# A change to a kernel

A Trainium2 kernel in Tile for eight cores. Each change is traced through the code before it is run; then its result is given, and at the end why.

## The inputs

From the reference program:

~~~python
D_MODEL = 2048
BATCH = 1
SEQ = 256
DEPTH = 1
N_ATTN_HEADS = 8
HEAD_DIM = 128
D_ATTN = N_ATTN_HEADS * HEAD_DIM
D_CONV = D_MODEL - D_ATTN
D_MIX = D_ATTN + D_CONV
D_IN = 3 * D_ATTN + 2 * D_CONV
DILATED_BRANCHES = ((128, 1), (512, 4), (2048, 16))
BLK = 128
CONV_WIDTH = 31
D_FF = ((-(-8 * D_MODEL // 3) + 255) // 256) * 256
D_PLE = 256
EPS = 1e-6
kernel_name = "hymba_dilated_attn_conformer_conv_hybrid"
_drawn_inputs = setup_float32
def setup_float32(seed: int = 0) -> dict:
    key = jax.random.key(0)
    ks = jax.random.split(key, 20)
    def nrm(k, shape, scale):
        return jax.random.normal(k, shape, jnp.float32) * scale
    def gain(k, n):
        return 1.0 + 0.02 * jax.random.normal(k, (DEPTH, n), jnp.float32)
    return {
        "x": nrm(ks[0], (BATCH, SEQ, D_MODEL), 1.0),
        "p": nrm(ks[1], (DEPTH, BATCH, SEQ, D_PLE), 1.0),
        "g_mix": gain(ks[2], D_MODEL),
        "w_in": nrm(ks[3], (DEPTH, D_MODEL, D_IN), D_MODEL ** -0.5),
        "w_dw": nrm(ks[4], (DEPTH, CONV_WIDTH, 1, D_CONV), CONV_WIDTH ** -0.5),
        "b_dw": nrm(ks[5], (DEPTH, D_CONV), 0.02),
        "g_conv_ln": gain(ks[6], D_CONV),
        "b_conv_ln": nrm(ks[7], (DEPTH, D_CONV), 0.02),
        "w_out": nrm(ks[8], (DEPTH, D_MIX, D_MODEL), D_MIX ** -0.5),
        "g_ffn": gain(ks[9], D_MODEL),
        "w_gate": nrm(ks[10], (DEPTH, D_MODEL, D_FF), D_MODEL ** -0.5),
        "w_up": nrm(ks[11], (DEPTH, D_MODEL, D_FF), D_MODEL ** -0.5),
        "w_down": nrm(ks[12], (DEPTH, D_FF, D_MODEL), D_FF ** -0.5),
        "g_ple": gain(ks[13], D_MODEL),
        "w_pgate": nrm(ks[14], (DEPTH, D_MODEL, D_MODEL), D_MODEL ** -0.5),
        "b_pgate": nrm(ks[15], (DEPTH, D_MODEL), 0.02),
        "w_ple": nrm(ks[16], (DEPTH, D_PLE, D_MODEL), D_PLE ** -0.5),
        "g_final": 1.0 + 0.02 * jax.random.normal(ks[17], (D_MODEL,), jnp.float32),
    }
def setup_float32(seed=0):
    import zlib
    import numpy as np
    out = dict(_drawn_inputs(seed))
    spreads = {}
    factors = {'g_mix': 5.547,
     'b_dw': 10.19,
     'g_conv_ln': 18.975,
     'b_conv_ln': 19.963,
     'g_ffn': 4.358,
     'g_ple': 64.0,
     'b_pgate': 64.0,
     'g_final': 8.0}
    for name, (base, spread) in spreads.items():
        noise = np.random.default_rng([zlib.crc32(name.encode()), seed]).standard_normal(out[name].shape)
        drawn = base * np.exp(spread * noise) if base else spread * noise
        out[name] = __import__('jax').numpy.asarray(drawn.astype(out[name].dtype))
    for name, factor in factors.items():
        out[name] = (out[name] * factor).astype(out[name].dtype)
    return out
def setup_inputs():
    return {k: jnp.asarray(v).astype(jnp.bfloat16) for k, v in setup_float32(0).items()}
~~~

## The kernel

This version passes the check below.

~~~python
import numpy as np
import concourse.bass as bass
from concourse import mybir
from concourse.replica_groups import get_hbm_peer
AX = ("core_a", "core_b", "hbm")
AXD = ("hbm", "core_a", "core_b")
BLK = [(r % 2) * 4 + r // 2 for r in range(8)]
BF = mybir.dt.bfloat16
F32 = mybir.dt.float32
ALU = mybir.AluOpType
ACT = mybir.ActivationFunctionType
D = 2048
EPS = 1e-6
RD = float(D) ** -0.5
W = 31
GROUPS = [list(range(8))]
def input_shard_spec():
    return {
        "x": (None, None, "hbm"),
        "g_mix": (None, "hbm"),
        "w_in": (None, "hbm", None),
        "w_dw": (None, None, None, AX),
        "b_dw": (None, AX),
        "g_conv_ln": (None, AX),
        "b_conv_ln": (None, AX),
        "w_out": (None, None, AXD),
        "g_ffn": (None, AXD),
        "w_gate": (None, None, AX),
        "w_up": (None, None, AX),
        "w_down": (None, AX, None),
        "g_ple": (None, AXD),
        "w_pgate": (None, None, AXD),
        "b_pgate": (None, AXD),
        "w_ple": (None, None, AXD),
        "g_final": (AXD,),
    }
def _mask_bias():
    q = np.arange(128)[:, None]
    def logcnt(dist):
        ok = dist >= 0
        cnt = (
            (ok & (dist <= 128)).astype(np.float64)
            + (ok & (dist % 4 == 0))
            + (ok & (dist % 16 == 0))
        )
        return np.where(cnt > 0, np.log(np.maximum(cnt, 1.0)), -1e30)
    diag = logcnt(q - np.arange(128)[None, :])
    prev = logcnt(q + 128 - np.arange(128)[None, :])
    return -np.concatenate([prev, diag], axis=1).astype(np.float32)
def kernel(tc, ins, outs):
    nc = tc.nc
    E = mybir.EngineType
    mask_dram = nc.inline_tensor(_mask_bias(), name="attn_mask_bias")
    with (
        tc.sbuf_pool(name="sb", bufs=1) as sb,
        tc.psum_pool(name="ps", bufs=1) as ps,
    ):
        _body(tc, nc, ins, outs, sb, ps, mask_dram, E)
def _body(tc, nc, ins, outs, sb, ps, mask_dram, E):
    out = outs[0][0]
    def T(name, shape, dt=BF, **kw):
        return sb.tile(shape, dt, name=name, **kw)
    cnt = [0]
    def bank(n, shape, dt=F32):
        cnt[0] += 1
        return ps.tile(shape, dt, name=f"ps{cnt[0]}", tag=f"b{n}")
    dep_sync = lambda: mybir.DependencyInfo(
        mybir.DependencyClass.Sync, mybir.DependencyReason.DATA
    )
    def after(inst, *befores):
        for b in befores:
            if b is not None:
                tc.add_manual_dep(inst.ins, b.ins.name, dep_sync(), reason="order")
        return inst
    r_ss = T("r_ss", [128, 2], F32)
    r_z = [T(f"r_z{i}", [128, 256], F32) for i in range(5)]
    r_st = [T(f"r_st{h}", [128, 8, 3], F32) for h in range(2)]
    r_at = [T(f"r_at{h}", [128, 8, 128]) for h in range(2)]
    r_cv = [T(f"r_cv{h}", [128, 8, 128]) for h in range(2)]
    r_h1 = [[T(f"r_h10{ct}", [128, 8, 128]) for ct in range(2)], T("r_h11", [128, 8, 2, 128])]
    r_s1 = [T(f"r_s1{h}", [128, 8], F32) for h in range(2)]
    r_dn = [[T(f"r_dn{h}{ct}", [128, 8, 128]) for ct in range(2)] for h in range(2)]
    r_h2 = [[T(f"r_h2{h}{ct}", [128, 8, 128]) for ct in range(2)] for h in range(2)]
    r_s2 = [T(f"r_s2{h}", [128, 8], F32) for h in range(2)]
    r_h3 = [T("r_h30", [128, 8, 256]), T("r_h31", [128, 2, 8, 128])]
    r_s3 = [T(f"r_s3{h}", [128, 8], F32) for h in range(2)]
    shared = [r_ss, *r_z, *r_st, *r_at, *r_cv, *r_h1[0], r_h1[1], *r_s1, *r_dn[0], *r_dn[1], *r_h2[0], *r_h2[1], *r_s2, *r_h3, *r_s3]
    with (
        tc.manual_schedule(),
        tc.collective(
            replica_groups=GROUPS,
            shared_outs=[t[:] for t in shared],
            sems=len(shared) + 2,
        ) as cc,
    ):
        sem_of = {id(t): s for t, s in zip(shared, cc.sems)}
        pair_done = cc.sems[len(shared)]
        h3_sem = cc.sems[len(shared) + 1]
        pair_srcs = []
        def send(dst, src):
            d = dst[:]
            if len(d.shape) == 4:
                d = d.rearrange("p r a b -> p r (a b)")
            elif len(d.shape) == 2:
                d = d.unsqueeze(2)
            s = src
            if len(s.shape) == 3:
                s = s.rearrange("p a b -> p (a b)")
            inc = cc.remote_dma_broadcast_einops(
                d, s, remote_sem=sem_of[id(dst)], repeat="R p f -> S p R f"
            )
            cc.wait_inc(sem_of[id(dst)], inc, acquire=[dst[:]])
            return cc.last_trigger
        def exchange(dst, src):
            inc = cc.remote_dma_broadcast_einops(
                dst[:], src, remote_sem=sem_of[id(dst)], rearrange="R P S F -> S P R F"
            )
            cc.wait_inc(sem_of[id(dst)], inc, acquire=[dst[:]])
            return cc.last_trigger
        def pair_send(dst, src):
            for arm in tc.SwitchCoreId([E.Pool], n=128):
                peer = get_hbm_peer(arm.pa)
                tr = cc.remote_dma(
                    dst[:], src, remote_sem=sem_of[id(dst)], pid=peer.peer_pid,
                    routing_id=peer.peer_routing_id, dma_engine_mask=peer.peer_dma_mask, local_sem=pair_done,
                )
            pair_srcs.append(src)
            cc.wait_inc(sem_of[id(dst)], 16, acquire=[dst[:]])
        spin = T("spin", [128, 512])
        nc.vector.memset(spin[:], 0.0)
        def warm_pe(n, b=6):
            pw = bank(b, [128, 512])
            for _ in range(n):
                nc.tensor.matmul(pw[:], lhsT=spin[:, 0:128], rhs=spin[:], start=True, stop=True)
        warm_pe(5)
        xs = T("xs", [128, 2, 1024], tag="s4")
        xv = ins["x"][0].rearrange("(h p) d -> p h d", p=128)
        vt0 = T("vt0", [8, 128])
        vtA = T("vtA", [32, 128])
        vtB = T("vtB", [6, 128])
        nc.scalar.dma_start(out=vt0[:], in_=ins["g_mix"][0].rearrange("(c p) -> c p", p=128))
        nc.scalar.dma_start(out=vtA[0:31, :], in_=ins["w_dw"][0, :, 0, :])
        nc.scalar.dma_start(out=vtA[31:32, :], in_=ins["b_dw"][:, :])
        warm = T("warm", [128, 2], F32)
        nc.vector.memset(warm[:, 0:1], 0.0)
        nc.scalar.activation(out=warm[:, 1:2], in_=warm[:, 0:1], func=ACT.Tanh)
        for h in range(2):
            nc.sync.dma_start(out=xs[:, h, :], in_=xv[:, h, :])
        idb = T("idb", [128, 128])
        idf = T("idf", [128, 128], F32)
        onesf = T("onesf", [128, 128], F32)
        onesb = T("onesb", [128, 1])
        cst = T("cst", [128, 2], F32)
        mhalf = T("mhalf", [128, 2], F32)
        eps8 = T("eps8", [128, 3], F32)
        nc.gpsimd.memset(idb[:], 0.0)
        nc.gpsimd.affine_select(
            out=idb[:], in_=idb[:], compare_op=ALU.not_equal, fill=1.0, base=0,
            pattern=[[-1, 128]], channel_multiplier=1,
        )
        nc.gpsimd.dma_start(out=vtB[0:1, :], in_=ins["g_conv_ln"][:, :])
        nc.gpsimd.dma_start(out=vtB[1:2, :], in_=ins["b_conv_ln"][:, :])
        nc.gpsimd.dma_start(out=vtB[2:4, :], in_=ins["g_ffn"][0].rearrange("(c p) -> c p", p=128))
        nc.gpsimd.dma_start(out=vtB[4:6, :], in_=ins["g_ple"][0].rearrange("(c p) -> c p", p=128))
        nc.vector.tensor_copy(idf[:], idb[:])
        nc.vector.memset(onesf[:], 1.0)
        nc.vector.memset(onesb[:], 1.0)
        nc.vector.memset(mhalf[:], -0.5)
        nc.vector.memset(eps8[:, 0:2], 0.0)
        nc.vector.memset(eps8[:, 2:3], EPS / 8)
        nc.vector.memset(cst[:, 0:1], 1.0 / 1024)
        nc.vector.memset(cst[:, 1:2], -1.0 / 1024)
        dve_pid = nc.vector.partition_id()
        dve_own, dve_opp = dve_pid % 2, (dve_pid + 1) % 2
        up = T("up", [128, 30 + 256])
        nc.gpsimd.memset(up[:, 0:30], 0.0)
        pid = nc.sync.partition_id()
        win = T("win", [128, 8, 1280], tag="sw")
        wv = ins["w_in"][0].rearrange("(c p) n -> p c n", p=128)
        def load_win(j, *gate):
            for c in (0, 4):
                d = nc.sync.dma_start(
                    out=win[:, c : c + 4, j * 256 : (j + 1) * 256],
                    in_=wv[:, c : c + 4, bass.ds(pid // 2 * 256 + 1024 * j, 256)],
                )
                after(d, *gate)
        mask = T("mask", [128, 256], F32, tag="t6")
        pp = T("pp", [128, 2, 256], tag="g1")
        wple = T("wple", [128, 2, 256], tag="g2")
        xr = T("xr", [128, 2, 256])
        wo = T("wo", [128, 16, 256], tag="s7")
        wov = ins["w_out"][0].rearrange("(c p) n -> p c n", p=128)
        load_win(3)
        load_win(4)
        gm = T("gm", [128, 8], F32)
        hw = T("hw", [128, W], F32)
        hg = T("hg", [128, 2], F32)
        vec = T("vec", [128, 38], F32)
        ptg = bank(4, [128, 8], BF)
        nc.tensor.transpose(ptg[:], vt0[:], idb[0:8, 0:8])
        nc.vector.tensor_copy(gm[:], ptg[:])
        wdw = vec[:, 0:31]
        bdw, glnv, blnv = vec[:, 31:32], vec[:, 32:33], vec[:, 33:34]
        gffn, gple = vec[:, 34:36], vec[:, 36:38]
        ptv = bank(5, [128, 32], BF)
        def late_vec():
            ptw = bank(4, [128, 6], BF)
            nc.tensor.transpose(ptw[:], vtB[:], idb[0:6, 0:6])
            nc.vector.tensor_copy(vec[:, 32:38], ptw[:])
            nc.vector.tensor_scalar(out=hg[:], in0=vec[:, 32:34], scalar1=0.5, scalar2=None, op0=ALU.mult)
        ss = T("ss", [128, 2], F32)
        junk = T("junk", [128, 1024], tag="s3")
        xT = T("xT", [128, 8, 256], tag="s5")
        tmp0 = T("tmp0", [128, 2], F32)
        rx = T("rx", [128, 2], F32)
        rrow = T("rrow", [128, 256], F32, tag="t7")
        dg = T("dg", [128, 256], F32, tag="t3")
        diag = T("diag", [128, W, 128], tag="s6")
        def rstd_from(dst, ms):
            nc.gpsimd.tensor_tensor(out=dst, in0=ms, in1=mhalf[:, 0 : dst.shape[1]], op=ALU.pow)
        def row_bcast(ps_ap, cols, dgt):
            for j, c in enumerate(cols):
                nc.vector.tensor_scalar(out=dgt[:, j * 128 : (j + 1) * 128], in0=idf[:], scalar1=c, scalar2=None, op0=ALU.mult)
            nc.tensor.matmul(ps_ap, lhsT=onesf[:], rhs=dgt[:, 0 : 128 * len(cols)], start=True, stop=True)
        def diag_dve(ks):
            for k in ks:
                nc.vector.tensor_scalar(out=diag[:, k, :], in0=idb[:], scalar1=hw[:, k : k + 1], scalar2=None, op0=ALU.mult)
        def diag_pool(ks):
            for k in ks:
                nc.gpsimd.tensor_scalar(out=diag[:, k, :], in0=idb[:], scalar1=hw[:, k : k + 1], scalar2=None, op0=ALU.mult)
        def diag_act(ks):
            for k in ks:
                nc.scalar.activation(out=diag[:, k, :], in_=idb[:], func=ACT.Copy, scale=hw[:, k : k + 1])
        op_ss = None
        for h in range(2):
            op_ss = nc.scalar.activation(out=junk[:], in_=xs[:, h, :], func=ACT.Square, scale=RD, accum_out=ss[:, h : h + 1])
            for c4 in (0, 4):
                pt = bank(h * 2 + c4 // 4, [128, 4, 128], BF)
                for c in range(4):
                    nc.tensor.transpose(pt[:, c, :], xs[:, h, (c4 + c) * 128 : (c4 + c + 1) * 128], idb[:])
                nc.vector.tensor_tensor(
                    out=xT[:, c4 : c4 + 4, h * 128 : (h + 1) * 128], in0=pt[:],
                    in1=gm[:, c4 : c4 + 4].unsqueeze(2).to_broadcast([128, 4, 128]), op=ALU.mult,
                )
            if h == 0:
                nc.tensor.transpose(ptv[:], vtA[:], idb[0:32, 0:32])
        pair_send(r_ss, ss[:])
        act_opp = (nc.scalar.partition_id() + 1) % 2
        load_win(0, op_ss)
        load_win(1)
        nc.scalar.activation(out=hw[:], in_=ptv[:, 0:31], func=ACT.Copy, scale=0.5)
        nc.scalar.copy(out=vec[:, 31:32], in_=ptv[:, 31:32])
        diag_dve(range(0, 2))
        nc.vector.scalar_tensor_tensor(out=tmp0[:], in0=ss[:], scalar=EPS, in1=r_ss[:], op0=ALU.add, op1=ALU.add)
        rstd_from(rx[:], tmp0[:])
        diag_pool((28, 29, 30))
        diag_act(range(16, 21))
        diag_dve(range(2, 6))
        for j in range(2):
            nc.vector.tensor_scalar(out=dg[:, j * 128 : (j + 1) * 128], in0=idf[:], scalar1=rx[:, j : j + 1], scalar2=None, op0=ALU.mult)
        diag_dve(range(6, 11))
        def z_mm(z, j, ks=range(16)):
            for i in ks:
                b, c = i // 4 % 2, i // 8 * 4 + i % 4
                nc.tensor.matmul(
                    z[:, b, :], lhsT=win[:, c, j * 256 + b * 128 : j * 256 + (b + 1) * 128], rhs=xT[:, c, :],
                    start=i == 0, stop=c == 7, skip_group_check=True,
                )
        def blk(z, b):
            return z[:, bass.ds(b, 1), :].rearrange("p a b -> p (a b)")
        zs = [T(f"zs{i}", [128, 256], F32) for i in range(5)]
        uc = [T(f"uc{h}", [128, 2, 128], F32) for h in range(2)]
        st = [T(f"st{h}", [128, 3], F32) for h in range(2)]
        tots = [T(f"tots{h}", [128, 3], F32) for h in range(2)]
        lns = [T(f"lns{h}", [128, 2], F32) for h in range(2)]
        dgl = [T(f"dgl{h}", [128, 256], F32, tag=f"t{4 + h}") for h in range(2)]
        yc = [T(f"yc{h}", [128, 3, 128], F32) for h in range(2)]
        co = [T(f"co{h}", [128, 128]) for h in range(2)]
        def conv(h, ks=range(W), pc=None):
            pc = pc or bank(h, [128, 128])
            for k in ks:
                nc.tensor.matmul(pc[:], lhsT=diag[:, k, :], rhs=up[:, h * 128 + k : h * 128 + k + 128], start=k == 0, stop=k == W - 1)
            return pc
        def conv_ev(h, pc):
            nc.vector.tensor_scalar(out=uc[h][:, 0, :], in0=pc[:], scalar1=bdw, scalar2=None, op0=ALU.add)
            nc.vector.tensor_tensor(out=uc[h][:, 1, :], in0=uc[h][:, 0, :], in1=uc[h][:, 0, :], op=ALU.mult)
        def conv_stats(h):
            pst = bank(4 + h, [128, 3])
            nc.tensor.matmul(pst[:, 0:2], lhsT=uc[h][:, 0, :], rhs=cst[:], start=True, stop=True)
            nc.tensor.matmul(pst[:, 2:3], lhsT=uc[h][:, 1, :], rhs=cst[:, 0:1], start=True, stop=True)
            op = nc.vector.tensor_tensor(out=st[h][:], in0=pst[:], in1=eps8[:], op=ALU.add)
            send(r_st[h], st[h][:])
            return op
        def ln_a(h, mid=None):
            t, L = tots[h], lns[h]
            nc.vector.tensor_reduce(
                out=t[:], in_=r_st[h][:].rearrange("p r f -> p f r"), axis=mybir.AxisListType.X, op=ALU.add
            )
            if mid is not None:
                mid()
            nc.vector.scalar_tensor_tensor(
                out=L[:, 0:1], in0=t[:, 0:1], scalar=t[:, 1:2], in1=t[:, 2:3], op0=ALU.mult, op1=ALU.add
            )
            rstd_from(L[:, 1:2], L[:, 0:1])
            nc.vector.tensor_scalar(out=dgl[h][:, 0:128], in0=idf[:], scalar1=t[:, 0:1], scalar2=None, op0=ALU.mult)
        def ln_mean(h):
            plm = bank(0 + h, [128, 128])
            nc.tensor.matmul(plm[:], lhsT=onesf[:], rhs=dgl[h][:, 0:128], start=True, stop=True)
            return plm
        def ln_y(h, plm):
            nc.vector.tensor_tensor(out=yc[h][:, 0, :], in0=uc[h][:, 0, :], in1=plm[:], op=ALU.subtract)
        def ln_d(h):
            nc.scalar.activation(out=dgl[h][:, 128:256], in_=idf[:], func=ACT.Copy, scale=lns[h][:, 1:2])
        def ln_b(h):
            d2 = dgl[h][:, 128:256]
            plr = bank(4 + h, [128, 128])
            nc.tensor.matmul(plr[:], lhsT=onesf[:], rhs=d2, start=True, stop=True)
            return plr
        def ln_c(h, plr, pre=None, mid=None):
            y = yc[h]
            nc.vector.tensor_tensor(out=y[:, 1, :], in0=y[:, 0, :], in1=plr[:], op=ALU.mult)
            nc.scalar.activation(out=y[:, 2, :], in_=y[:, 1, :], func=ACT.Tanh, scale=hg[:, 0:1], bias=hg[:, 1:2])
            if pre is not None:
                pre()
            nc.vector.tensor_scalar(
                out=y[:, 0, :], in0=y[:, 1, :], scalar1=hg[:, 0:1], scalar2=hg[:, 1:2], op0=ALU.mult, op1=ALU.add
            )
            if mid is not None:
                mid()
            op = nc.vector.scalar_tensor_tensor(
                out=co[h][:], in0=y[:, 2, :], scalar=1.0, in1=y[:, 0, :], op0=ALU.add, op1=ALU.mult
            )
            send(r_cv[h], co[h][:])
            return op
        wgu_ = [None] * 8
        wgv = ins["w_gate"][0].rearrange("(c p) n -> p c n", p=128)
        wuv = ins["w_up"][0].rearrange("(c p) n -> p c n", p=128)
        def wgu(k, a, b):
            return wgu_[k // 2][:, k % 2, a:b]
        def load_gu(i, *gate):
            kp, o = i // 2, i % 2
            if o == 0:
                wgu_[kp] = T(f"wgu{kp}", [128, 2, 1472], tag=f"s{kp}")
            ks = slice(2 * BLK[kp], 2 * BLK[kp] + 2)
            d = nc.sync.dma_start(out=wgu_[kp][:, :, o * 768 : o * 768 + 704], in_=(wgv, wuv)[o][:, ks, :])
            after(d, *gate)
        def gu_pad(kp):
            nc.gpsimd.tensor_copy(wgu_[kp][:, :, 704:768], wgu_[kp][:, :, 1408:1472])
        def load_wo(q, *gate):
            after(nc.sync.dma_start(out=wo[:, q * 4 : q * 4 + 4, :], in_=wov[:, q * 4 : q * 4 + 4, :]), *gate)
        cvs = T("cvs", [128, 256], F32, tag="t1")
        cgs = T("cgs", [128, 256], F32, tag="t0")
        tg = T("tg", [128, 256], F32, tag="t2")
        zcv = bank(6, [128, 2, 256])
        z_mm(zcv, 3)
        nc.scalar.copy(out=zs[0][:], in_=blk(zcv, act_opp))
        pair_send(r_z[0], zs[0][:])
        diag_act(range(21, 28))
        zcg = bank(7, [128, 2, 256])
        z_mm(zcg, 4, range(8))
        pr = bank(5, [128, 256])
        nc.tensor.matmul(pr[:], lhsT=onesf[:], rhs=dg[:], start=True, stop=True)
        nc.vector.tensor_copy(rrow[:], pr[:])
        late_vec()
        z_mm(zcg, 4, range(8, 16))
        diag_dve(range(11, 16))
        op_cg = nc.vector.tensor_tensor(out=zs[1][:], in0=blk(zcg, dve_opp), in1=rrow[:], op=ALU.mult)
        pair_send(r_z[1], zs[1][:])
        nc.vector.tensor_tensor(out=cgs[:], in0=blk(zcg, dve_own), in1=rrow[:], op=ALU.mult)
        load_win(2, op_cg)
        nc.sync.dma_start(out=mask[:], in_=mask_dram[:, :])
        nc.vector.tensor_tensor(out=cvs[:], in0=blk(zcv, dve_own), in1=r_z[0][:], op=ALU.add)
        nc.vector.tensor_tensor(out=cvs[:], in0=cvs[:], in1=rrow[:], op=ALU.mult)
        zq = bank(2, [128, 2, 256])
        z_mm(zq, 0)
        for h in range(2):
            sl = slice(h * 128, (h + 1) * 128)
            nc.vector.tensor_tensor(out=cgs[:, sl], in0=cgs[:, sl], in1=r_z[1][:, sl], op=ALU.add)
            nc.scalar.activation(out=tg[:, sl], in_=cgs[:, sl], func=ACT.Tanh, scale=0.5)
        for h in range(2):
            sl = slice(h * 128, (h + 1) * 128)
            nc.vector.scalar_tensor_tensor(
                out=up[:, 30 + h * 128 : 30 + (h + 1) * 128], in0=tg[:, sl], scalar=1.0, in1=cvs[:, sl],
                op0=ALU.add, op1=ALU.mult,
            )
        qT = T("qT", [128, 256])
        kT = T("kT", [128, 256])
        op_q = nc.scalar.copy(out=zs[2][:], in_=blk(zq, act_opp))
        pair_send(r_z[2], zs[2][:])
        load_wo(0, op_q)
        load_wo(1)
        load_wo(2)
        load_wo(3)
        zk = bank(3, [128, 2, 256])
        z_mm(zk, 1, range(0, 8))
        pc0 = conv(0)
        conv_ev(0, pc0)
        z_mm(zk, 1, range(8, 16))
        op_k = nc.vector.tensor_tensor(out=zs[3][:], in0=blk(zk, dve_opp), in1=rrow[:], op=ALU.mult)
        pair_send(r_z[3], zs[3][:])
        ks = T("ks", [128, 256], F32)
        nc.vector.tensor_tensor(out=ks[:], in0=blk(zk, dve_own), in1=rrow[:], op=ALU.mult)
        vv = [T(f"vv{h}", [128, 128]) for h in range(2)]
        zv = bank(6, [128, 2, 2, 128])
        def zv_mm(h, ks=range(8)):
            for c in ks:
                nc.tensor.matmul(
                    zv[:, h, :, :].rearrange("p a b -> p (a b)"), lhsT=xT[:, c, h * 128 : (h + 1) * 128],
                    rhs=win[:, c, 512:768], start=c == 0, stop=c == 7,
                )
        zv_mm(0, range(0, 2))
        op_st = [conv_stats(0)]
        nc.vector.tensor_tensor(out=qT[:], in0=blk(zq, dve_own), in1=r_z[2][:], op=ALU.add)
        nc.vector.scalar_tensor_tensor(out=qT[:], in0=qT[:], scalar=-(128.0**-0.5), in1=rrow[:], op0=ALU.mult, op1=ALU.mult)
        after(nc.sync.dma_start(out=xr[:], in_=xv[:, :, bass.ds(pid // 2 * 256, 256)]), op_st[0])
        load_gu(0, op_k)
        zv_mm(0, range(2, 8))
        nc.vector.tensor_tensor(out=kT[:], in0=ks[:], in1=r_z[3][:], op=ALU.add)
        ln_a(0)
        zv_mm(1)
        for h in range(2):
            op_v = nc.scalar.activation(
                out=zs[4][:, h * 128 : (h + 1) * 128], in_=zv[:, h, bass.ds(act_opp, 1), :].rearrange("p a d -> p (a d)"),
                func=ACT.Copy, scale=rx[:, h : h + 1],
            )
        pair_send(r_z[4], zs[4][:])
        load_gu(1, op_v)
        load_gu(2)
        sA = bank(2, [128, 128])
        sB = bank(3, [128, 256])
        nc.tensor.matmul(sA[:], lhsT=qT[:, 0:128], rhs=kT[:, 0:128], start=True, stop=True)
        nc.tensor.matmul(sB[:], lhsT=qT[:, 128:256], rhs=kT[:, :], start=True, stop=True)
        sm = [T("smA", [128, 128], F32, tag="g4"), T("smB", [128, 256], F32, tag="g0")]
        pe_ = [T("peA", [128, 128]), T("peB", [128, 256])]
        pn = [T("pnA", [128, 128]), T("pnB", [128, 256])]
        nmx, den, rden = (T(n, [128, 2], F32) for n in ("nmx", "den", "rden"))
        def softmax_a(h):
            mk = mask[:, 128:256] if h == 0 else mask[:, :]
            nc.vector.tensor_tensor_reduce(
                out=sm[h][:], in0=(sA, sB)[h][:], in1=mk, scale=1.0, scalar=3.0e38,
                op0=ALU.add, op1=ALU.min, accum_out=nmx[:, h : h + 1],
            )
            nc.scalar.activation(
                out=pe_[h][:], in_=sm[h][:], func=ACT.Exp, scale=-1.0, bias=nmx[:, h : h + 1], accum_out=den[:, h : h + 1]
            )
        def softmax_b(h):
            nc.vector.reciprocal(rden[:, h : h + 1], den[:, h : h + 1])
            nc.vector.tensor_scalar(out=pn[h][:], in0=pe_[h][:], scalar1=rden[:, h : h + 1], scalar2=None, op0=ALU.mult)
        h1f = [T(f"h1f{h}", [128, 2, 128], F32) for h in range(2)]
        h1p = [T(f"h1p{h}", [128, 2, 128], F32) for h in range(2)]
        h1g = [[T(f"h1g0{ct}", [128, 128]) for ct in range(2)], T("h1g1", [128, 2, 128])]
        sq1 = [T(f"sq1{h}", [128, 2, 128]) for h in range(2)]
        s1 = [T(f"s1{h}", [128, 1], F32) for h in range(2)]
        def out_x(h, ct, b):
            po = bank(b, [128, 128])
            nc.tensor.matmul(po[:], lhsT=xr[:, h, ct * 128 : (ct + 1) * 128], rhs=idb[:], start=True, stop=False)
            return po
        def out_half(h, ct, po, first, rr, stop):
            for r in range(8):
                nc.tensor.matmul(
                    po[ct][:], lhsT=wo[:, first + r, ct * 128 : (ct + 1) * 128], rhs=rr[:, r, :],
                    start=False, stop=stop and r == 7,
                )
        def out_ev(h, ct, po):
            g = h1g[0][ct][:] if h == 0 else h1g[1][:, ct, :]
            op = nc.vector.tensor_scalar(out=g, in0=po[ct][:], scalar1=gffn[:, ct : ct + 1], scalar2=None, op0=ALU.mult)
            nc.scalar.activation(out=sq1[h][:, ct, :], in_=po[ct][:], func=ACT.Square, scale=RD)
            return op
        pTs = T("pTs", [128, 3, 128])
        pT = bank(7, [128, 128], BF)
        pT2 = bank(2, [128, 2, 128], BF)
        ao = [T(f"ao{h}", [128, 128]) for h in range(2)]
        pc1 = conv(1, range(0, 3))
        plm0 = ln_mean(0)
        softmax_a(0)
        ln_d(0)
        softmax_a(1)
        ln_y(0, plm0)
        conv(1, range(3, 12), pc1)
        softmax_b(0)
        nc.tensor.transpose(pT[:], pn[0][:], idb[:])
        nc.vector.tensor_copy(pTs[:, 0, :], pT[:])
        plr0 = ln_b(0)
        conv(1, range(12, 18), pc1)
        oT = [None, None]
        def take_v(h):
            nc.vector.scalar_tensor_tensor(
                out=vv[h][:], in0=zv[:, h, bass.ds(dve_own, 1), :].rearrange("p a d -> p (a d)"), scalar=rx[:, h : h + 1],
                in1=r_z[4][:, h * 128 : (h + 1) * 128], op0=ALU.mult, op1=ALU.add,
            )
        def mid0():
            take_v(1)
            oT[0] = bank(5, [128, 128])
            nc.tensor.matmul(oT[0][:], lhsT=vv[0][:], rhs=pTs[:, 0, :], start=True, stop=True)
            nc.scalar.copy(out=ao[0][:], in_=oT[0][:])
            send(r_at[0], ao[0][:])
        op_cv = [ln_c(0, plr0, lambda: take_v(0), mid0)]
        conv(1, range(18, W), pc1)
        softmax_b(1)
        conv_ev(1, pc1)
        def h1_ev(h, po):
            for ct in range(2):
                nc.scalar.copy(out=h1f[h][:, ct, :], in_=po[ct][:])
                nc.scalar.activation(out=h1p[h][:, ct, :], in_=po[ct][:], func=ACT.Copy, scale=gple[:, ct : ct + 1])
        oT[1] = bank(3, [128, 128])
        nc.tensor.transpose(pT2[:, 0, :], pn[1][:, 0:128], idb[:])
        nc.tensor.transpose(pT2[:, 1, :], pn[1][:, 128:256], idb[:])
        warm_pe(1, 7)
        nc.scalar.copy(out=pTs[:, 1:3, :], in_=pT2[:])
        nc.tensor.matmul(oT[1][:], lhsT=vv[0][:], rhs=pTs[:, 1, :], start=True, stop=False)
        nc.tensor.matmul(oT[1][:], lhsT=vv[1][:], rhs=pTs[:, 2, :], start=False, stop=True)
        poA = [out_x(0, 0, 0), out_x(0, 1, 4)]
        op_ao1 = nc.scalar.copy(out=ao[1][:], in_=oT[1][:])
        load_gu(3, op_ao1)
        gu_pad(0)
        op_st.append(conv_stats(1))
        send(r_at[1], ao[1][:])
        out_half(0, 0, poA, 0, r_at[0], False)
        out_half(0, 0, poA, 8, r_cv[0], True)
        ln_a(1)
        out_ev(0, 0, poA)
        send(r_h1[0][0], h1g[0][0][:])
        out_half(0, 1, poA, 0, r_at[0], False)
        out_half(0, 1, poA, 8, r_cv[0], True)
        ln_d(1)
        plm1 = ln_mean(1)
        out_ev(0, 1, poA)
        send(r_h1[0][1], h1g[0][1][:])
        ln_y(1, plm1)
        poB = [out_x(1, 0, 7), out_x(1, 1, 6)]
        out_half(1, 0, poB, 0, r_at[1], False)
        plr1 = ln_b(1)
        gu_pad(1)
        op_cv.append(ln_c(1, plr1))
        out_half(1, 1, poB, 0, r_at[1], False)
        h1_ev(0, poA)
        load_gu(4, op_cv[1])
        load_gu(5)
        cc.wait_inc(pair_done, 16 * len(pair_srcs), acquire_for_writing=pair_srcs, block_collective=True)
        ppT = T("ppT", [128, 4, 128], tag="g3")
        ple5 = T("ple5", [128, 2, 256], F32)
        def ple_t():
            pTp = bank(6, [128, 4, 128], BF)
            for kc in range(2):
                for h in range(2):
                    nc.tensor.transpose(pTp[:, kc * 2 + h, :], pp[:, h, kc * 128 : (kc + 1) * 128], idb[:])
            nc.scalar.copy(out=ppT[:], in_=pTp[:])
        def ple_mm():
            ppl = bank(7, [128, 2, 256])
            for h in range(2):
                for kc in range(2):
                    nc.tensor.matmul(ppl[:, h, :], lhsT=ppT[:, kc * 2 + h, :], rhs=wple[:, kc, :], start=kc == 0, stop=kc == 1)
            nc.scalar.activation(out=ple5[:], in_=ppl[:], func=ACT.Copy, scale=0.5)
        def tok_stats(h, b, sq, s, rdst):
            pst = bank(b, [128, 1])
            for ct in range(2):
                nc.tensor.matmul(pst[:], lhsT=sq[:, ct, :], rhs=onesb[:], start=ct == 0, stop=ct == 1)
            nc.vector.tensor_scalar(out=s[:], in0=pst[:], scalar1=EPS / 8, scalar2=None, op0=ALU.add)
            return send(rdst, s[:])
        r1 = [T(f"r1{h}", [128, 1], F32) for h in range(2)]
        r1t = [T(f"r1t{h}", [128, 2], F32) for h in range(2)]
        r1row = [T(f"r1row{h}", [128, 128], F32) for h in range(2)]
        dg1 = [T(f"dg1{h}", [128, 128], F32) for h in range(2)]
        def tok_rstd(h, rsrc, rt, rd):
            nc.vector.tensor_reduce(out=rt[:, 0:1], in_=rsrc[:], axis=mybir.AxisListType.X, op=ALU.add)
            rstd_from(rd[:], rt[:, 0:1])
        gub = [[bank(g, [128, 4, 128]) for g in range(3)], None]
        def acc_list(g):
            if g < 2:
                return [
                    (t * 2 + i, lambda k, t=t, i=i: wgu(k, t * 768 + (2 * g + i) * 128, t * 768 + (2 * g + i + 1) * 128))
                    for t in range(2)
                    for i in range(2)
                ]
            return [
                (0, lambda k: wgu(k, 512, 640)),
                (1, lambda k: wgu(k, 768 + 512, 768 + 640)),
                (2, lambda k: wgu(k, 640, 768)),
            ]
        def gu_mm(h, ks, banks=(0, 1, 2)):
            for g in banks:
                for k in ks:
                    for n, (slot, w) in enumerate(acc_list(g)):
                        nc.tensor.matmul(
                            gub[h][g][:, slot, :], lhsT=w(k), rhs=r_h1[0][k % 2][:, k // 2, :] if h == 0 else r_h1[1][:, k // 2, k % 2, :],
                            start=k == 0 and n == 0, stop=k == 15, skip_group_check=True,
                        )
        act = [[None] * 4, [None] * 4]
        def gu_evac(h, g):
            b = gub[h][g]
            n = 2 if g < 2 else 1
            row = r1row[h][:].unsqueeze(1).to_broadcast([128, n, 128])
            gs = T(f"gs{h}{g}", [128, n, 128], F32, tag=f"g{2 * h + g}" if g < 2 else f"gs2{h}")
            us, tt, aa = (T(f"{nm}{h}{g}", [128, n, 128]) for nm in ("us", "tt", "aa"))
            ac = T(f"ac{h}{g}", [128, n, 128])
            nc.vector.tensor_tensor(out=gs[:], in0=b[:, 0:n, :], in1=row, op=ALU.mult)
            nc.scalar.activation(out=tt[:], in_=gs[:], func=ACT.Tanh, scale=0.5)
            nc.vector.tensor_tensor(out=us[:], in0=b[:, n : 2 * n, :], in1=row, op=ALU.mult)
            nc.vector.scalar_tensor_tensor(out=aa[:], in0=tt[:], scalar=1.0, in1=gs[:], op0=ALU.add, op1=ALU.mult)
            nc.vector.scalar_tensor_tensor(out=ac[:], in0=aa[:], scalar=0.5, in1=us[:], op0=ALU.mult, op1=ALU.mult)
            act[h][g] = ac
            if g == 2:
                gs5, us5, tt5, aa5 = (T(f"{nm}{h}5", [64, 128], dt) for nm, dt in (("gs", F32), ("us", BF), ("tt", BF), ("aa", BF)))
                ac5 = T(f"ac{h}5", [128, 128])
                nc.gpsimd.memset(ac5[64:128, :], 0.0)
                nc.vector.tensor_tensor(out=gs5[:], in0=b[0:64, 2, :], in1=r1row[h][0:64, :], op=ALU.mult)
                nc.scalar.activation(out=tt5[:], in_=gs5[:], func=ACT.Tanh, scale=0.5)
                nc.vector.tensor_tensor(out=us5[:], in0=b[64:128, 2, :], in1=r1row[h][64:128, :], op=ALU.mult)
                nc.vector.scalar_tensor_tensor(out=aa5[:], in0=tt5[:], scalar=1.0, in1=gs5[:], op0=ALU.add, op1=ALU.mult)
                nc.vector.scalar_tensor_tensor(out=ac5[0:64, :], in0=aa5[:], scalar=0.5, in1=us5[:], op0=ALU.mult, op1=ALU.mult)
                act[h][3] = ac5
        def gu_row(h):
            pr1 = bank(6 + h, [128, 128])
            row_bcast(pr1[:], [r1[h][:, 0:1]], dg1[h])
            nc.scalar.copy(out=r1row[h][:], in_=pr1[:])
        gu_mm(0, (0, 2))
        for ct in range(2):
            out_half(1, ct, poB, 8, r_cv[1], True)
            op_h1 = out_ev(1, ct, poB)
        send(r_h1[1], h1g[1][:])
        tok_stats(0, 5, sq1[0], s1[0], r_s1[0])
        for i in range(6, 10):
            load_gu(i, op_h1)
        nc.sync.dma_start(out=pp[:], in_=ins["p"][0, 0].rearrange("(h p) d -> p h d", p=128))
        nc.sync.dma_start(out=wple[:], in_=ins["w_ple"][0].rearrange("(c p) n -> p c n", p=128))
        for i in range(10, 16):
            load_gu(i)
        dwn = T("dwn", [128, 6, D], tag="sw")
        wdv = ins["w_down"][0]
        for c in range(5):
            nc.sync.dma_start(out=dwn[:, c, :], in_=wdv[c * 128 : (c + 1) * 128, :])
        nc.sync.dma_start(out=dwn[0:64, 5, :], in_=wdv[640:704, :])
        gu_mm(0, (1, 3))
        gu_pad(2)
        tok_stats(1, 4, sq1[1], s1[1], r_s1[1])
        h1_ev(1, poB)
        gub[1] = [bank(3 + g, [128, 4, 128]) for g in range(3)]
        gu_mm(0, range(4, 6))
        for h in range(2):
            tok_rstd(h, r_s1[h], r1t[h], r1[h])
        for kp in range(3, 8):
            gu_pad(kp)
        nc.gpsimd.memset(dwn[64:128, 5, :], 0.0)
        gu_mm(1, range(0, 6))
        gu_row(0)
        gu_row(1)
        for k in range(6, 10, 2):
            gu_mm(0, range(k, k + 2))
            if k == 6:
                ple_t()
                gu_mm(1, range(k, k + 2))
                ple_mm()
        gu_mm(0, range(10, 16))
        for g in range(3):
            gu_evac(0, g)
        for g in range(3):
            gu_mm(1, range(8, 16), banks=(g,))
            gu_evac(1, g)
        wpg = [T(f"wpg{i}", [128, 8, 256], tag=f"s{i}") for i in range(2)]
        wpv = ins["w_pgate"][0].rearrange("(c p) n -> p c n", p=128)
        for kh in range(2):
            nc.sync.dma_start(out=wpg[kh][:], in_=wpv[:, kh * 8 : kh * 8 + 8, :])
        bpg = T("bpg", [128, 256])
        gfin = T("gfin", [128, 256])
        nc.sync.dma_start(out=bpg[:], in_=ins["b_pgate"][0:1, :].to_broadcast([128, 256]))
        nc.sync.dma_start(out=gfin[:], in_=ins["g_final"][:].unsqueeze(0).to_broadcast([128, 256]))
        h2f = [T(f"h2f{h}", [128, 2, 128], F32) for h in range(2)]
        h2g = [T(f"h2g{h}", [128, 2, 128]) for h in range(2)]
        sq2 = [T(f"sq2{h}", [128, 2, 128]) for h in range(2)]
        s2 = [T(f"s2{h}", [128, 1], F32) for h in range(2)]
        r2 = [T(f"r2{h}", [128, 1], F32) for h in range(2)]
        r2t = [T(f"r2t{h}", [128, 2], F32) for h in range(2)]
        dnS = [[T(f"dnS{h}{ct}", [128, 8, 128]) for ct in range(2)] for h in range(2)]
        def down(h, ct, rh):
            last = h == ct == rh == 1
            if last:
                pd2 = [bank(6, [128, 2, 128]), bank(3, [128, 2, 128])]
            else:
                pd = bank(((6, 7, 0, 1), (3, 4, 5))[h][2 * ct + rh], [128, 4, 128])
            for i in range(4):
                col = (BLK[rh * 4 + i] * 2 + ct) * 128
                po = pd2[i // 2][:, i % 2, :] if last else pd[:, i, :]
                for c in range(6):
                    rhs = act[h][c // 2][:, c % 2, :] if c < 4 else act[h][2][:, 0, :] if c == 4 else act[h][3][:]
                    nc.tensor.matmul(po, lhsT=dwn[:, c, col : col + 128], rhs=rhs, start=c == 0, stop=c == 5)
            dst = dnS[h][ct][:, rh * 4 : rh * 4 + 4, :]
            if last:
                nc.vector.tensor_copy(dst[:, 0:2, :], pd2[0][:])
                nc.scalar.copy(out=dst[:, 2:4, :], in_=pd2[1][:])
            elif rh == 0:
                nc.vector.tensor_copy(dst, pd[:])
            else:
                nc.scalar.copy(out=dst, in_=pd[:])
            if rh == 1:
                exchange(r_dn[h][ct], dnS[h][ct][:])
        def combine(h, ct):
            pc = bank(((2, 7), (6, 7))[h][ct], [128, 128])
            for r in range(8):
                nc.tensor.matmul(pc[:], lhsT=idb[:], rhs=r_dn[h][ct][:, r, :], start=r == 0, stop=r == 7)
            nc.vector.scalar_tensor_tensor(
                out=h2g[h][:, ct, :], in0=pc[:], scalar=gple[:, ct : ct + 1], in1=h1p[h][:, ct, :], op0=ALU.mult, op1=ALU.add
            )
            send(r_h2[h][ct], h2g[h][:, ct, :])
            nc.vector.tensor_tensor(out=h2f[h][:, ct, :], in0=pc[:], in1=h1f[h][:, ct, :], op=ALU.add)
            nc.scalar.activation(out=sq2[h][:, ct, :], in_=h2f[h][:, ct, :], func=ACT.Square, scale=RD)
        lg = [T(f"lg{h}", [128, 256], F32, tag=f"t{h}") for h in range(2)]
        th_ = [T(f"th{h}", [128, 256], F32, tag=f"t{4 + h}") for h in range(2)]
        ee = [T(f"ee{h}", [128, 256], F32, tag=f"t{2 + h}") for h in range(2)]
        h3 = [T(f"h3{h}", [128, 256], F32, tag=f"t{6 + h}") for h in range(2)]
        h3g = [T(f"h3g{h}", [128, 256]) for h in range(2)]
        s3 = [T(f"s3{h}", [128, 1], F32) for h in range(2)]
        s3e = [T(f"s3e{h}", [128, 1], F32) for h in range(2)]
        r3 = [T(f"r3{h}", [128, 1], F32) for h in range(2)]
        r3t = [T(f"r3t{h}", [128, 2], F32) for h in range(2)]
        h2p = [T(f"h2p{h}", [128, 256], F32) for h in range(2)]
        h2pg = [T(f"h2pg{h}", [128, 256], F32) for h in range(2)]
        eg = [T(f"eg{h}", [128, 256], F32) for h in range(2)]
        pleg = T("pleg", [128, 2, 256], F32)
        for h in range(2):
            nc.gpsimd.tensor_tensor(out=pleg[:, h, :], in0=ple5[:, h, :], in1=gfin[:], op=ALU.mult)
        jk = T("jk", [128, 256])
        oo = [T(f"oo{h}", [128, 8, 256], tag=f"s{2 + h}") for h in range(2)]
        def h2_rows(h):
            ht = bank(1 if h == 0 else 0, [128, 2, 128])
            for ct in range(2):
                nc.tensor.transpose(ht[:, ct, :], h2f[h][:, ct, :], idf[:])
            nc.vector.tensor_tensor(out=h2p[h][:], in0=ple5[:, h, :], in1=ht[:].rearrange("p a b -> p (a b)"), op=ALU.add)
            nc.gpsimd.tensor_tensor(out=h2pg[h][:], in0=h2p[h][:], in1=gfin[:], op=ALU.mult)
        def pgate_mm(h, ks=range(16), pg=None):
            pg = pg or bank(4 + h, [128, 256])
            for k in ks:
                m = 2 * BLK[k % 8] + k // 8
                nc.tensor.matmul(pg[:], lhsT=r_h2[h][k // 8][:, k % 8, :], rhs=wpg[m // 8][:, m % 8, :], start=k == 0, stop=k == 15)
            return pg
        def gate(h, pg):
            nc.vector.scalar_tensor_tensor(out=lg[h][:], in0=pg[:], scalar=r2[h][:, 0:1], in1=bpg[:], op0=ALU.mult, op1=ALU.add)
            nc.scalar.activation(out=th_[h][:], in_=lg[h][:], func=ACT.Tanh, scale=0.5)
        def h3_mul(h):
            nc.vector.tensor_tensor(out=eg[h][:], in0=th_[h][:], in1=pleg[:, h, :], op=ALU.mult)
            nc.gpsimd.tensor_tensor(out=ee[h][:], in0=th_[h][:], in1=ple5[:, h, :], op=ALU.mult)
        def h3_out(h):
            nc.vector.tensor_tensor(out=h3g[h][:], in0=eg[h][:], in1=h2pg[h][:], op=ALU.add)
        def h3_part(j):
            sem = h3_sem if j else sem_of[id(r_h3[1])]
            inc = cc.remote_dma_broadcast_einops(
                r_h3[1][:, j, :, :], h3g[1][:, j * 128 : (j + 1) * 128], remote_sem=sem, repeat="R p f -> S p R f"
            )
            cc.wait_inc(sem, inc, acquire=[r_h3[1][:, j, :, :]])
        def h3_sum(h):
            nc.vector.tensor_tensor(out=h3[h][:], in0=ee[h][:], in1=h2p[h][:], op=ALU.add)
            nc.scalar.activation(out=jk[:], in_=h3[h][:], func=ACT.Square, scale=RD, accum_out=s3[h][:])
        def s3_send(h):
            nc.vector.tensor_scalar(out=s3e[h][:], in0=s3[h][:], scalar1=EPS / 8, scalar2=None, op0=ALU.add)
            send(r_s3[h], s3e[h][:])
        def final(h):
            ov = out[h * 128 : (h + 1) * 128, :].rearrange("p (s f) -> p s f", s=2)
            def piece(eng, s, a, b):
                o = oo[h][:, s * 4 + a : s * 4 + b, :]
                if h:
                    o = o.rearrange("p q (j f) -> p q j f", j=2)
                    i = r_h3[h][:].rearrange("p j (q s) f -> p s q j f", s=2)[:, s, a:b, :, :]
                else:
                    i = r_h3[h][:].rearrange("p (q s) f -> p s q f", s=2)[:, s, a:b, :]
                if eng is nc.scalar:
                    nc.scalar.activation(out=o, in_=i, func=ACT.Copy, scale=r3[h][:, 0:1])
                else:
                    nc.vector.tensor_scalar(out=o, in0=i, scalar1=r3[h][:, 0:1], scalar2=None, op0=ALU.mult)
            def store(eng, s, a, b):
                eng.dma_start(out=ov[:, s, a * 256 : b * 256], in_=oo[h][:, s * 4 + a : s * 4 + b, :].rearrange("p q f -> p (q f)"))
            piece(nc.scalar, 1, 3, 4)
            piece(nc.vector, 0, 0, 2)
            store(nc.sync, 0, 0, 2)
            piece(nc.vector, 0, 2, 4)
            store(nc.scalar, 0, 2, 4)
            piece(nc.vector, 1, 0, 3)
            store(nc.sync, 1, 0, 4)
        down(0, 0, 0)
        down(0, 0, 1)
        down(0, 1, 0)
        down(0, 1, 1)
        down(1, 0, 0)
        down(1, 0, 1)
        combine(0, 0)
        combine(0, 1)
        down(1, 1, 0)
        tok_stats(0, 0, sq2[0], s2[0], r_s2[0])
        down(1, 1, 1)
        tok_rstd(0, r_s2[0], r2t[0], r2[0])
        combine(1, 0)
        pg0 = pgate_mm(0, range(0, 12))
        h2_rows(0)
        combine(1, 1)
        pgate_mm(0, range(12, 16), pg0)
        gate(0, pg0)
        pg1 = pgate_mm(1, range(0, 4))
        tok_stats(1, 2, sq2[1], s2[1], r_s2[1])
        pgate_mm(1, range(4, 8), pg1)
        h3_mul(0)
        h3_out(0)
        send(r_h3[0], h3g[0][:])
        tok_rstd(1, r_s2[1], r2t[1], r2[1])
        h3_sum(0)
        h2_rows(1)
        s3_send(0)
        pgate_mm(1, range(8, 16), pg1)
        gate(1, pg1)
        h3_mul(1)
        h3_out(1)
        h3_part(0)
        h3_sum(1)
        tok_rstd(0, r_s3[0], r3t[0], r3[0])
        s3_send(1)
        h3_part(1)
        final(0)
        tok_rstd(1, r_s3[1], r3t[1], r3[1])
        final(1)
~~~

## The check

Each version is built for the chip and then run in the instruction-level simulator with its race detector on. The run must end, and the outputs must be finite and agree with the reference within bounds. A version can fail by a data race, a semaphore race, a deadlock, NaN or inf, wrong values, a read of memory that it has not written, or a refusal by the build. The simulator fills memory that was never written with NaN and refuses most reads of bytes that still belong to an earlier tile. Tile gives a tile its slot at its first write; tiles of one tag take their slots in the order in which the code first writes them, while other ready work may be reordered; a deadlock over slots is found when the kernel is built.

## Change 1, to the kernel above

~~~diff
--- before.py
+++ after.py
@@ -185,8 +185,8 @@
                 )
                 after(d, *gate)
         mask = T("mask", [128, 256], F32, tag="t6")
-        pp = T("pp", [128, 2, 256], tag="g1")
-        wple = T("wple", [128, 2, 256], tag="g2")
+        pp = T("pp", [128, 2, 256])
+        wple = T("wple", [128, 2, 256])
         xr = T("xr", [128, 2, 256])
         wo = T("wo", [128, 16, 256], tag="s7")
         wov = ins["w_out"][0].rearrange("(c p) n -> p c n", p=128)
@@ -509,12 +509,12 @@
         nc.scalar.copy(out=pTs[:, 1:3, :], in_=pT2[:])
         nc.tensor.matmul(oT[1][:], lhsT=vv[0][:], rhs=pTs[:, 1, :], start=True, stop=False)
         nc.tensor.matmul(oT[1][:], lhsT=vv[1][:], rhs=pTs[:, 2, :], start=False, stop=True)
-        poA = [out_x(0, 0, 0), out_x(0, 1, 4)]
         op_ao1 = nc.scalar.copy(out=ao[1][:], in_=oT[1][:])
         load_gu(3, op_ao1)
         gu_pad(0)
         op_st.append(conv_stats(1))
         send(r_at[1], ao[1][:])
+        poA = [out_x(0, 0, 3), out_x(0, 1, 4)]
         out_half(0, 0, poA, 0, r_at[0], False)
         out_half(0, 0, poA, 8, r_cv[0], True)
         ln_a(1)
@@ -524,8 +524,9 @@
         out_half(0, 1, poA, 8, r_cv[0], True)
         ln_d(1)
         plm1 = ln_mean(1)
-        out_ev(0, 1, poA)
+        op_h1 = out_ev(0, 1, poA)
         send(r_h1[0][1], h1g[0][1][:])
+        load_gu(4, op_h1)
         ln_y(1, plm1)
         poB = [out_x(1, 0, 7), out_x(1, 1, 6)]
         out_half(1, 0, poB, 0, r_at[1], False)
@@ -534,10 +535,10 @@
         op_cv.append(ln_c(1, plr1))
         out_half(1, 1, poB, 0, r_at[1], False)
         h1_ev(0, poA)
-        load_gu(4, op_cv[1])
-        load_gu(5)
+        load_gu(5, op_cv[1])
+        load_gu(6)
         cc.wait_inc(pair_done, 16 * len(pair_srcs), acquire_for_writing=pair_srcs, block_collective=True)
-        ppT = T("ppT", [128, 4, 128], tag="g3")
+        ppT = T("ppT", [128, 4, 128])
         ple5 = T("ple5", [128, 2, 256], F32)
         def ple_t():
             pTp = bank(6, [128, 4, 128], BF)
@@ -619,17 +620,15 @@
             op_h1 = out_ev(1, ct, poB)
         send(r_h1[1], h1g[1][:])
         tok_stats(0, 5, sq1[0], s1[0], r_s1[0])
-        for i in range(6, 10):
+        for i in range(7, 16):
             load_gu(i, op_h1)
-        nc.sync.dma_start(out=pp[:], in_=ins["p"][0, 0].rearrange("(h p) d -> p h d", p=128))
-        nc.sync.dma_start(out=wple[:], in_=ins["w_ple"][0].rearrange("(c p) n -> p c n", p=128))
-        for i in range(10, 16):
-            load_gu(i)
         dwn = T("dwn", [128, 6, D], tag="sw")
         wdv = ins["w_down"][0]
         for c in range(5):
             nc.sync.dma_start(out=dwn[:, c, :], in_=wdv[c * 128 : (c + 1) * 128, :])
         nc.sync.dma_start(out=dwn[0:64, 5, :], in_=wdv[640:704, :])
+        nc.sync.dma_start(out=pp[:], in_=ins["p"][0, 0].rearrange("(h p) d -> p h d", p=128))
+        nc.sync.dma_start(out=wple[:], in_=ins["w_ple"][0].rearrange("(c p) n -> p c n", p=128))
         gu_mm(0, (1, 3))
         gu_pad(2)
         tok_stats(1, 4, sq1[1], s1[1], r_s1[1])
@@ -646,16 +645,15 @@
         gu_row(1)
         for k in range(6, 10, 2):
             gu_mm(0, range(k, k + 2))
-            if k == 6:
-                ple_t()
-                gu_mm(1, range(k, k + 2))
-                ple_mm()
+            gu_mm(1, range(k, k + 2) if k < 8 else ())
         gu_mm(0, range(10, 16))
         for g in range(3):
             gu_evac(0, g)
         for g in range(3):
             gu_mm(1, range(8, 16), banks=(g,))
             gu_evac(1, g)
+        ple_t()
+        ple_mm()
         wpg = [T(f"wpg{i}", [128, 8, 256], tag=f"s{i}") for i in range(2)]
         wpv = ins["w_pgate"][0].rearrange("(c p) n -> p c n", p=128)
         for kh in range(2):
@@ -801,9 +799,9 @@
         tok_rstd(1, r_s2[1], r2t[1], r2[1])
         h3_sum(0)
         h2_rows(1)
-        s3_send(0)
         pgate_mm(1, range(8, 16), pg1)
         gate(1, pg1)
+        s3_send(0)
         h3_mul(1)
         h3_out(1)
         h3_part(0)
~~~

### Trace

1. The diff, hunk by hunk.
 - `pp` and `wple` lose tags `g1`, `g2` and get slots of their own.
 - `poA` moves below `conv_stats(1)` and `send(r_at[1], ...)`; its first bank goes from 0 to 3.
 - `load_gu(4, op_h1)` moves up, gated on `out_ev(0, 1, poA)`.
 - `load_gu(5, op_cv[1])` and `load_gu(6)` follow; `ppT` loses tag `g3`.
 - `range(7, 16)` loads are all gated on `op_h1`; the `pp` and `wple` loads go behind the `dwn` loads.
 - `ple_t`, `ple_mm` leave the `k` loop and go after the evacuations.
 - `s3_send(0)` moves below `gate(1, pg1)`.

2. Space. `pp` is 2*256*2 = 1024 B, `wple` 1024, `ppT` 4*128*2 = 1024. Tags `g0` to `g3` keep 1024 B through `gs00`, `gs01`, `gs10`, `gs11`, so growth is 3072 B. Total per partition, in 32 B units:
 - shared receive tiles 46496; `spin` 1024;
 - `s0`..`s5` 6*5888, `s6` 7936, `s7` 8192: 51456;
 - `vt0` to `up` 2784; `sw` 24576; `t0`..`t7` 8192; `g0`..`g4` 4608. Subtotal 139136;
 - the three new slots 3072, `xr` 1024, `gm`/`hw`/`hg`/`vec` 352, `ss`/`tmp0`/`rx` 96: 143680;
 - `zs` 5120, conv and LN tiles 5824, q/k/v 2560, softmax 1632, `h1f` to `s1` 6208, `pTs`/`ao` 1280: 166304;
 - `ple5` 2048, `r1` group 2176, gate/up evacuation 14336, `bpg`/`gfin` 1024: 185888;
 - `h2f` to `r2t` 4288, `dnS` 8192, `h3g` to `r3t` 1280, `h2p`/`h2pg`/`eg`/`pleg` 8192, `jk` 512: 208352.
 The Trainium skill's SBUF page gives about 208 KiB usable. That leaves about 4,500 B, and the tiles fit.

3. Does bank 3 come free for `poA[0]`? Tag `b3` in order: `zk`, `sB`, `oT[1]`, now `poA[0]`, later `gub[1][0]`. `oT[1]` is written by two matmuls and read only by `op_ao1 = nc.scalar.copy(out=ao[1][:], in_=oT[1][:])`, which now stands before `out_x(0, 0, 3)`. In the new order PE waits on that ACT copy; the copy waits only on matmuls already ahead of it on PE. No cycle. (Bank 3 above the old place of `poA` would have blocked; the move is what makes it legal.)

4. What follows on bank 3? `poA[0]` is last read by `h1_ev(0, poA)`, on ACT. `gub[1] = [bank(3 + g, ...)]` comes later and is first written in `gu_mm(1, range(0, 6))`. The slot release orders PE behind ACT, so no collision of a PE write with an ACT read is left open.

5. Bank 4: `plr0` is read in `ln_c(0, ...)`, then `poA[1]`, then `tok_stats(1, 4, ...)` after `h1_ev(0, poA)`, then `gub[1][1]`. `conv_stats(1)` uses bank 5, after `oT[0]` was copied. Bank 0 now goes from `plm0`, read by `ln_y(0, plm0)`, straight to `gub[0][0]`; `plm1` is on bank 1. Each reader precedes the next first write.

6. Accumulation in `poA`: `out_x` has `start=True, stop=False` and is first in each bank; `out_half` adds 8 matmuls from `r_at[0]` and 8 from `r_cv[0]`. `poA[0]` and `poA[1]` hold different banks, so neither start clears the other's bits. Sums are unchanged.

7. Is the `load_gu(4, op_h1)` gate circular? The load sits on the sync queue behind `load_gu(3, op_ao1)`. `out_ev(0, 1)` on VectorE needs `out_half(0, 1)`, hence `wo`, `r_at[0]`, `r_cv[0]`. All `wo` loads are earlier on the same queue, and no later sync load feeds that path. `op_h1` is assigned on the line above. `load_gu(4)` makes `wgu2` in tag `s2`, which has no earlier tile.

8. `load_gu(6)`: 6 // 2 = 3, o = 0, so `wgu3` is made in `s3`, whose earlier tile is `junk`, written only by the two Square activations. They end long before; the slot wait covers it. `load_gu(7)` then fills columns 768..1471 of the same tile. `range(7, 16)` makes kp 4 at i = 8 (`s4`, `xs`), 5 at 10 (`s5`, `xT`, last read in `zv_mm(1)`), 6 at 12 (`s6`, `diag`, last read in `conv(1)`), 7 at 14 (`s7`, `wo`, last read in `out_half(1, ct, poB, 8, ...)`). All those reads precede. The 16 indices 0..15 each appear once.

9. Does a pad read unwritten columns? `gu_pad(2)` reads 1408:1472 of `wgu2`, written by `load_gu(5)`; pads 3 to 7 come after every load. Closed by program order and the tracked dependency.

10. `pp` and `wple` loads sit behind `dwn`. `dwn` takes `sw` from `win`, whose last reader is `zv_mm(1)`, so the queue does not stall there on anything later. `ple_t` reads `pp` much further on, under the same name; every element was written by the DMA.

11. The `k` loop: k = 6 gives `gu_mm(1, range(6, 8))`; k = 8 gives `gu_mm(1, ())`, which emits nothing. Half 1 runs 0..5, 6..7, then 8..15 per bank: each once, with start only at k = 0 and n = 0.

12. Moved `ple_t`, `ple_mm`: bank 6 goes `poB[1]`, `pr1` of `gu_row(0)`, `pTp`, then `down(0, 0, 0)`. Bank 7 goes `poB[0]`, `pr1` of `gu_row(1)`, `ppl`, then `down(0, 0, 1)`. `pr1` is copied to `r1row` before. `pTp` is read by the ACT copy into `ppT`, which `ple_mm` waits for; `ppl` is read into `ple5`. ACT's queue ahead of these holds tanh ops fed by earlier matmuls only. The first readers of `ple5`, the `pleg` products and `h2_rows(0)`, come after.

13. `s3_send(0)`: between the old and new places stand `pgate_mm(1, range(8, 16), pg1)` and `gate(1, pg1)`, neither of which sends. The order of remote sends is therefore unchanged, and `r_s3[0]` keeps its own semaphore. `h3_sum(0)` still precedes as writer of `s3[0]`; the reader `tok_rstd(0, r_s3[0], ...)` still follows. `gate(1)` needs `r_s2[1]` and `r_h2[1]`, whose sends come earlier on all cores, so no core waits on a peer's later send.

14. Weighing. No waits were removed with the moved blocks, and no operand changed engine or memory. The riskiest new access is the `out_x(0, 0, 3)` write into bank 3, closed by the earlier `op_ao1` copy and the slot release; next is the 3 KiB of space, with about 4,500 B spare. The forecast is a pass.

Verdict before the run: it passes the check (chance of passing: 91 in 100).

### Result

The version passed the check.

## Why change 1 passed

A near version deadlocked:

~~~text
concourse.bass_interp.DeadlockException: Deadlock detected!
Tile gs10_1890 (needed by I-1895, InstTensorTensor from kernel.py::597) is waiting for a slot of tag 'g2' of pool 'sb' (bufs=1); all of that tag's slots are held by wple_188.
If the tiles on a line above must be live at the same time, raise bufs= for their tag or give some of them another tag.
Core 0, ins I-1896, InstActivation from kernel.py::598 deadlocked waiting for instruction I-1895, InstTensorTensor from kernel.py::597 to complete in instruction I-1896
Core 0, ins I-1897, InstTensorTensor from kernel.py::599 deadlocked waiting for instruction I-1895, InstTensorTensor from kernel.py::597 to start in instruction I-1897
[cut]
~~~

From that version to this one:

~~~diff
--- before.py
+++ after.py
@@ -186,6 +186,6 @@
                 after(d, *gate)
         mask = T("mask", [128, 256], F32, tag="t6")
-        pp = T("pp", [128, 2, 256], tag="g1")
-        wple = T("wple", [128, 2, 256], tag="g2")
+        pp = T("pp", [128, 2, 256])
+        wple = T("wple", [128, 2, 256])
         xr = T("xr", [128, 2, 256])
         wo = T("wo", [128, 16, 256], tag="s7")
@@ -539,5 +539,5 @@
         load_gu(6)
         cc.wait_inc(pair_done, 16 * len(pair_srcs), acquire_for_writing=pair_srcs, block_collective=True)
-        ppT = T("ppT", [128, 4, 128], tag="g3")
+        ppT = T("ppT", [128, 4, 128])
         ple5 = T("ple5", [128, 2, 256], F32)
         def ple_t():
~~~

The change moves `ple_t()` and `ple_mm()` behind both rounds of `gu_evac`. In that order the danger is a slot, not a bank. For `g` below 2, `gs` takes tag `g{2 * h + g}`, so `gs10` takes `g2`. With `wple` also on `g2` and its last reader now after `gu_evac(1, g)`, the slot could not come free. That is the printed failure: `gs10_1890 (needed by I-1895...)` waits while `g2` is "held by wple_188".

The message shows I-1896 (the Tanh) waiting for I-1895. From the code, the ACT copy of `ppT` is queued behind that Tanh, `ple_mm` reads `ppT`, and only `ple_mm` reads `wple`. The loop closes: I-1895 waits for `ple_mm`, which waits for the copy, which waits for I-1896, which waits for I-1895. The message's visible part shows only the first links; the rest is read from the code.

`wple = T("wple", [128, 2, 256])` gives the weights a slot of their own and breaks the loop. In the earlier kernel the tag was safe because `ple_mm()` ran inside the `k == 6` trip, before any `gu_evac`.

The rule, from the message and code: a tag with one slot passes to the next tile only after the holder's last reader, which must not wait for that next tile. Tile finds such a deadlock while building, so no program exists.

On a chip. No chip run of this version is shown, and a pass in the simulator leaves that open.

The trace in hindsight. The forecast was right, but the real risk was never tested: step 2 treats the untagged tiles as space only, and step 14 ranks the bank 3 write first. Step 12 came nearest. Its "tanh ops fed by earlier matmuls only" is false: the Tanh reads `gs`, written by VectorE once it has its `g` slot, the link where the near version stopped. Step 3's "Tag `b3` in order: `zk`" is false at its start: the transposes' `bank(h * 2 + c4 // 4, ...)` gives bank 3 at `h` = 1, `c4` = 4, earlier. Its remark that bank 3 at the old place of `poA` would have blocked does not follow either: PE would there have waited for the `op_ao1` copy, which waits only on matmuls ahead of `poA` and not on `poA` itself. Step 7's "on the line above" is off by one, since `send(r_h1[0][1], h1g[0][1][:])` stands between. Step 14's "No waits were removed with the moved blocks" is false: `load_gu(6)` loses its `op_h1` gate, and `load_gu(4)` trades `op_cv[1]` for the earlier `op_h1`. Step 2's sums recount to 208352 B and about 4,500 B spare. The pass settles space and bank 3 for the simulator.

To carry over. When a tile's last reader moves later past other tiles of its one-slot tag, check whether that reader, through the data it reads and the queues of the engines that write that data as well as its own engine's queue, waits for one of those tiles' first writers.
